# A change to a kernel

A Trainium2 kernel in Tile for eight cores. Each change is traced through the code before it is run; then its result is given, and at the end why.

## The inputs

From the reference program:

~~~python
D_MODEL = 1024
BATCH = 1
SEQ = 512
DEPTH = 1
CHUNK = 64
D_MIX = D_MODEL
RET_WIDTH = D_MIX // 2
RET_HEADS = 4
RET_HEAD_DIM = RET_WIDTH // RET_HEADS
POOL_WIDTH = D_MIX - RET_WIDTH
POOL_WINDOWS = (2, 4, 8, 16)
POOL_GROUPS = len(POOL_WINDOWS)
POOL_GROUP_WIDTH = POOL_WIDTH // POOL_GROUPS
D_IN = 4 * RET_WIDTH + POOL_WIDTH
ROPE_BASE = 10000.0
N_EXPERTS = 32
TOP_K = 4
D_FF_EXPERT = D_MODEL
SWIGLU_LIMIT = 7.0
SWIGLU_ALPHA = 1.702
MOE_BLOCK = 128
EPS = 1e-6
kernel_name = "hybrid_retention_pool_moe_block"
_drawn_inputs = setup_float32
def setup_float32(seed: int = 0) -> dict:
    key = jax.random.key(0)
    ks = jax.random.split(key, 16)
    f32 = jnp.float32
    L, E, D, F = DEPTH, N_EXPERTS, D_MODEL, D_FF_EXPERT
    return {
        "x": jax.random.normal(ks[0], (BATCH, SEQ, D), f32),
        "norm_mix_w": 1.0 + 0.02 * jax.random.normal(ks[1], (L, D), f32),
        "w_in": jax.random.normal(ks[2], (L, D, D_IN), f32) * D ** -0.5,
        "ret_norm_w": 1.0 + 0.02 * jax.random.normal(ks[3], (L, RET_WIDTH), f32),
        "w_pool": jax.random.normal(ks[4], (L, POOL_GROUPS, POOL_GROUP_WIDTH, POOL_GROUP_WIDTH), f32) * POOL_GROUP_WIDTH ** -0.5,
        "pool_scale": 1.0 + 0.02 * jax.random.normal(ks[5], (L, POOL_WIDTH), f32),
        "w_out": jax.random.normal(ks[6], (L, D_MIX, D), f32) * D_MIX ** -0.5,
        "norm_ffn_w": 1.0 + 0.02 * jax.random.normal(ks[7], (L, D), f32),
        "w_router": jax.random.normal(ks[8], (L, D, E), f32) * D ** -0.5,
        "b_router": 0.01 * jax.random.normal(ks[9], (L, E), f32),
        "w_gu": jax.random.normal(ks[10], (L, E, D, 2 * F), f32) * D ** -0.5,
        "b_gu": 0.02 * jax.random.normal(ks[11], (L, E, 2 * F), f32),
        "w_down": jax.random.normal(ks[12], (L, E, F, D), f32) * F ** -0.5,
        "b_down": 0.02 * jax.random.normal(ks[13], (L, E, D), f32),
        "norm_final_w": 1.0 + 0.02 * jax.random.normal(ks[14], (D,), f32),
    }
def setup_float32(seed=0):
    import zlib
    import numpy as np
    out = dict(_drawn_inputs(seed))
    spreads = {}
    factors = {'ret_norm_w': 3.325, 'b_gu': 6.197, 'b_down': 7.044, 'norm_final_w': 2.87}
    for name, (base, spread) in spreads.items():
        noise = np.random.default_rng([zlib.crc32(name.encode()), seed]).standard_normal(out[name].shape)
        drawn = base * np.exp(spread * noise) if base else spread * noise
        out[name] = __import__('jax').numpy.asarray(drawn.astype(out[name].dtype))
    for name, factor in factors.items():
        out[name] = (out[name] * factor).astype(out[name].dtype)
    return out
def setup_inputs():
    return {k: jnp.asarray(v).astype(jnp.bfloat16) for k, v in setup_float32(0).items()}
~~~

## The kernel

This version passes the check below. Parts that the changes do not touch are left out, as marked.

~~~python
import numpy as np
import ml_dtypes
from concourse import bass, mybir
from concourse.libnrt import PhysicalAddress, get_dma_mask_from_physical, logical_to_physical_core_id
BF = mybir.dt.bfloat16
H16 = mybir.dt.float16
I32 = mybir.dt.int32
F32 = mybir.dt.float32
AF = mybir.ActivationFunctionType
OP = mybir.AluOpType
G8 = [list(range(8))]
EPS = 1e-6
CAP = 104
NWU, NWD, NW2 = 14, 8, 8
AHEAD = 3.1
HOLD = 12
def input_shard_spec():
    e8 = ("core_a", "core_b", "hbm")
    return {
        "w_gu": (None, e8, None, None),
        "b_gu": (None, e8, None),
        "w_down": (None, e8, None, None),
    }
def _tables():
    half = 64
# ... lines 26 to 63 left out
def kernel(tc, ins, outs):
# ... lines 65 to 72 left out
    V, S, P_, TE = nc.vector, nc.scalar, nc.gpsimd, nc.tensor
    def after(inst, prev, why):
        tc.add_manual_dep(inst.ins, prev.ins.name, mybir.DependencyInfo(mybir.DependencyClass.Sync, mybir.DependencyReason.DATA), reason=why)
    with tc.sbuf_pool(name="cst", bufs=1) as cp, \
            tc.sbuf_pool(name="wu", bufs=NWU) as wup, \
            tc.sbuf_pool(name="wd", bufs=NWD) as wdp:
        def T(shape, dt, name):
            return cp.tile(shape, dt, name=name)
# ... lines 81 to 89 left out
        def A(shape, dt, name):
            return ap.tile(shape, dt, name=name)
# ... lines 92 to 111 left out
        wfn = A([128, 512], BF, "wfn")
        wfl = T([128, 512], BF, "wfl")
        bdn = T([32, 1024], BF, "bdn")
        wo = A([128, 2, 1024], BF, "wo")
# ... lines 116 to 124 left out
        chain, held = [], []
        def paced(out, in_):
            i = D(out=out, in_=in_)
            if held:
                after(i, held.pop(), "the gates go first")
            ahead = 0.0
            for prev, us in chain[::-1]:
                ahead += us
                if ahead >= AHEAD:
                    after(i, prev, "load pacing")
                    break
            chain.append((i, max(0.2, np.prod(out.shape) * 2 / 330e3)))
        def load_win(b):
            D(out=win[b][:], in_=w_in[0, bass.ds(s * 512, 512), bass.ds(h * 128 + b * 512, 128)].rearrange("(j p) c -> p j c", p=128))
        def load_x(u):
            st = s if u == 0 else s1
            D(out=xa[:, 2 * u:2 * u + 2], in_=x[0, bass.ds(st * 256, 256), bass.ds(s * 512, 512)].rearrange("(a p) c -> p a c", p=128))
        load_x(0)
# ... lines 143 to 161 left out
        def late_small():
            paced(nrow[:, 0], ins["norm_ffn_w"][0:1, :])
            paced(nrow[:, 1], ins["norm_final_w"][:].rearrange("(o c) -> o c", o=1))
            paced(br[:], ins["b_router"][0:1, :])
            paced(bgr[:], ins["b_gu"][0].rearrange("e (b p) -> (e b) p", p=128))
        wu, wd = {}, {}
        seq = []
        for e in range(4):
            seq += [("u", e, g, gl) for g in range(4) for gl in range(2)]
            seq += [("q" if e == 3 else "d", e, g, 0) for g in range(4)]
        pools = {}
        def ring(kd, e, g, gl):
            i = g * 2 + gl
            return pools["late"] if (kd == "u" and ((e == 1 and i >= 6) or (e == 2 and i < NW2 - 2))) else wup
        def load(n):
            for _ in range(n):
                if not seq:
                    return
                kd, e, g, gl = seq.pop(0)
                if kd == "d":
                    t = wdp.tile([128, 2, 1024], BF, name="wd")
                    src = ins["w_down"][0, e, g * 256:g * 256 + 256, :].rearrange("(j p) c -> p j c", p=128)
                    wd[e, g] = t
                else:
                    t = ring(kd, e, g, gl).tile([128, 8, 256], BF, name="wu")
                    src = ins["w_gu"][0, e] if kd == "u" else ins["w_down"][0, e]
                    c0 = gl * 1024 + g * 256
                    src = src[:, c0:c0 + 256].rearrange("(j p) c -> p j c", p=128)
                    if kd == "u":
                        wu[e, g, gl] = t
                    else:
                        wd[e, g] = t
                nj = src.shape[1] // 2
# ... lines 195 to 210 left out
        NX = (776, 1152)
# ... lines 212 to 218 left out
        def route(src, dst, node):
            a, b = (logical_to_physical_core_id(k, node, trn_type="TRN2") for k in (src, dst))
            return get_dma_mask_from_physical(a, b), PhysicalAddress.from_phys(b)
        def swap(i):
            for arm in tc.SwitchCoreId([mybir.EngineType.Pool], n=256):
                me, node = arm.logical, arm.node_id_4
                eng, to = route(me, me ^ 1, node)
                cc.remote_dma(rcvt[i][:], sndt[i][:], remote_sem=sems[9 + i], pid=to.pnc, routing_id=to.rid, dma_engine_mask=eng)
                cc.wait_inc(sems[9 + i], bin(route(me ^ 1, me, node)[0]).count("1"), acquire=[rcvt[i][:]])
        def bcast(n, dst, src, **kw):
            return cc.remote_dma_broadcast_einops(dst, src, remote_sem=sems[n], **kw)
        cols = T([128, 4], F32, "cols")
        cols2 = T([128, 2], F32, "cols2")
        bgc = T([128, 64], F32, "bgc")
        x1h = T([128, 512], BF, "x1h")
        x1l = T([128, 512], BF, "x1l")
# ... lines 235 to 237 left out
        V.tensor_copy(out=identb[:], in_=ident)
# ... lines 239 to 242 left out
        banks = [pp.tile([128, 512], F32, name=f"bank{i}") for i in range(6)]
        if True:
# ... lines 245 to 247 left out
            def ps():
                turn[0] += 1
                return banks[turn[0] % 6]
            def tp(dt):
                return pt.tile([128, 512], F32, name="tp")[:].bitcast(dt)
            def heat(n, bank=4):
                for i in range(n):
                    TE.matmul(banks[bank][:], warm[:, 0:128], warm[:], start=True, stop=True)
# ... lines 256 to 269 left out
            rrow = A([128, 256], F32, "rrow")
            nwb = cols[:].unsqueeze(2).broadcast_to([128, 4, 128])
            msnd = snd[0][:, 768:776].bitcast(F32)
            mrcv = rcv[0][:, 768:776].bitcast(F32)
            tps = {}
            def square(t):
                S.activation(out=sqd[:, 0:512], in_=xa[:, t], func=AF.Square, accum_out=msnd[:, (t + 2) % 4:(t + 2) % 4 + 1])
            def turn_x(u):
                tps[u] = tp(BF)
                for a in range(2):
                    for j in range(4):
                        c0 = (a * 4 + j) * 128
                        TE.transpose(tps[u][:, c0:c0 + 128], xa[:, 2 * u + a, j * 128:j * 128 + 128], identb[:])
            def evac_x(u):
                for a in range(2):
                    c0 = u * 256 + a * 128
                    V.tensor_copy(out=xT[:, :, c0:c0 + 128], in_=tps[u][:, a * 512:a * 512 + 512].rearrange("p (j c) -> p j c", j=4))
            def fold(b, eng=P_):
                eng.tensor_tensor(out=wn[b][:, 0:2], in0=win[b][:, 0:2], in1=nwb[:, 0:2], op=OP.mult)
                V.tensor_tensor(out=wn[b][:, 2:4], in0=win[b][:, 2:4], in1=nwb[:, 2:4], op=OP.mult)
            def norm_rows():
                for i, dst in enumerate((wfn, wfl)):
                    acc = ps()
                    for hf in range(2):
                        TE.matmul(acc[hf * 64:hf * 64 + 64, :], ones[0:1, 0:64], nrow[:, i, hf * 512:hf * 512 + 512],
                                  start=True, stop=True, tile_position=(0, hf * 64))
                    S.copy(out=dst[:], in_=acc[:])
# ... lines 297 to 300 left out
            def proj_T(acc, b, c0, n):
                for j in range(4):
                    TE.matmul(acc[:, 0:n], wn[b][:, j, :], xT[:, j, c0:c0 + n], start=j == 0, stop=j == 3)
            def rope_apply(acc, c0, n, dst, nm, rope=rope):
                c = A([128, n], F32, nm + "c")
                r = A([128, n], F32, nm + "s")
                sl = slice(c0, c0 + n)
                V.tensor_tensor(out=c[:], in0=acc[:, sl], in1=rope[:, 0, sl], op=OP.mult)
                V.tensor_tensor(out=r[0:64], in0=acc[64:128, sl], in1=rope[64:128, 1, sl], op=OP.mult)
                V.tensor_tensor(out=r[64:128], in0=acc[0:64, sl], in1=rope[0:64, 1, sl], op=OP.mult)
                V.tensor_tensor(out=dst, in0=c[:], in1=r[:], op=OP.add)
            def natural(acc, b, tiles):
                for t in tiles:
                    for j in range(4):
                        TE.matmul(acc[:, t * 128:t * 128 + 128], xT[:, j, t * 128:t * 128 + 128], wn[b][:, j, :], start=t + j == 0, stop=j == 3, skip_group_check=True)
# ... lines 316 to 323 left out
            def score(m):
                acc = tp(F32)
                n0 = 128 if m == 1 else 0
                TE.matmul(acc[:, n0:256], kT[:, m * 128:m * 128 + 128], qT[:, n0:256], start=True, stop=True)
                V.scalar_tensor_tensor(out=sT[:, m, n0:256], in0=acc[:, n0:256], scalar=rstd[:, m:m + 1], in1=mask[m], op0=OP.mult, op1=OP.mult)
# ... lines 329 to 336 left out
            heat(2)
            def add(acc, c0, n, src):
                TE.matmul(acc[:, c0:c0 + n], identb[:], src, start=False, stop=True, skip_group_check=True)
            proj_T(lacc, 1, 256, 256)
# ... lines 341 to 347 left out
            S.copy(out=rope[64:128, 0], in_=rope[0:64, 0])
            V.tensor_scalar(out=rope[64:128, 1], in0=rope[0:64, 1], scalar1=-1.0, scalar2=None, op0=OP.mult)
            natural(vacc, 2, (0, 1, 2, 3))
            S.copy(out=snd[1][:, 0:256], in_=vacc[:, 256:512])
# ... lines 352 to 358 left out
            S.copy(out=snd[1][:, 1024:1152], in_=pacc[:, 128:256])
            add(kacc, 0, 256, rcv[0][:, 0:256])
            add(lacc, 0, 256, rcv[0][:, 256:512])
            add(qacc, 0, 256, rcv[0][:, 512:768])
            kosb = A([128, 256], F32, "kosb")
            S.copy(out=kosb[:], in_=lacc[:, 0:256])
            V.tensor_tensor(out=ms[:, 0:2], in0=msnd[:, 2:4], in1=mrcv[:, 0:2], op=OP.add)
            V.tensor_tensor(out=ms[:, 2:4], in0=msnd[:, 0:2], in1=mrcv[:, 2:4], op=OP.add)
            S.activation(out=lnm[:], in_=ms[:], func=AF.Ln, bias=epsc[:], scale=1.0 / 1024)
            S.activation(out=rstd[:], in_=lnm[:], func=AF.Exp, scale=-0.5)
            S.activation(out=mse[:], in_=lnm[:], func=AF.Exp)
            rope_apply(kacc, 0, 256, kT[:, 0:256], "k")
            for t in range(2):
                V.tensor_scalar(out=dg[:, t], in0=ident, scalar1=rstd[:, t:t + 1], scalar2=None, op0=OP.mult)
            rope_apply(qacc, 0, 256, qT[:], "q")
            V.tensor_tensor(out=rstd[:, 2:4], in0=rstd[:, 2:4], in1=tab[:, 896:898], op=OP.mult)
            swap(1)
            c_, r_ = A([128, 256], F32, "lc"), A([128, 256], F32, "ls")
            P_.tensor_tensor(out=c_[:], in0=kosb[:], in1=rope[:, 0, 256:512], op=OP.mult)
            P_.tensor_tensor(out=r_[0:64], in0=kosb[64:128], in1=rope[64:128, 1, 256:512], op=OP.mult)
            P_.tensor_tensor(out=r_[64:128], in0=kosb[0:64], in1=rope[0:64, 1, 256:512], op=OP.mult)
            P_.tensor_tensor(out=kT[:, 256:512], in0=c_[:], in1=r_[:], op=OP.add)
            for t in range(2):
                P_.tensor_scalar(out=dge[:, t], in0=identb[:], scalar1=mse[:, t:t + 1], scalar2=EPS, op0=OP.mult, op1=OP.mult)
# ... lines 383 to 387 left out
            score(1)
            add(vacc, 0, 512, rcv[1][:, 0:512])
            for t in range(4):
                S.activation(out=v[:, t], in_=vacc[:, t * 128:t * 128 + 128], func=AF.Copy, scale=rstd[:, t:t + 1])
            add(gacc, 0, 256, rcv[1][:, 512:768])
            add(pacc, 0, 256, rcv[1][:, 768:1024])
            add(pacc, 384, 128, rcv[1][:, 1024:1152])
            V.tensor_tensor(out=gw[:], in0=gacc[:, 0:256], in1=rrow[:], op=OP.mult)
            score(2)
            score(3)
            S.activation(out=sg[:], in_=gw[:], func=AF.Exp, scale=-1.0)
            for t in (0, 1, 3):
                S.activation(out=p[:, t], in_=pacc[:, t * 128:t * 128 + 128], func=AF.Copy, scale=rstd[:, t:t + 1])
            pc2 = tp(BF)
            TE.transpose(pc2[:, 0:2], small2[:], identb[0:2, 0:2])
            V.tensor_copy(out=cols2[:], in_=pc2[:, 0:2])
            oT = banks[0]
            for m in range(4):
                n0 = 128 if m == 1 else 0
                TE.matmul(oT[:, n0:256], v[:, m], sT[:, m, n0:256], start=m == 0, stop=m == 3, skip_group_check=True)
            pq = banks[1]
# ... lines 409 to 411 left out
            TE.matmul(pq[:, 128:256], p[:, 0], band[1], start=False, stop=True)
            S.activation(out=osq, in_=oT[:, 0:256], func=AF.Square)
            V.tensor_copy(out=pl, in_=pq[:, 0:256])
            V.tensor_scalar(out=sg[:], in0=sg[:], scalar1=1.0e18, scalar2=None, op0=OP.min)
            oms = banks[2]
            for t in range(2):
# ... lines 418 to 421 left out
            heat(2, 5)
            S.activation(out=orr[:], in_=oms[:, 0:256], func=AF.Ln)
            S.activation(out=sg[:], in_=sg[:], func=AF.Ln, bias=one1[:])
            V.scalar_tensor_tensor(out=orr[:], in0=orr[:], scalar=0.5, in1=sg[:], op0=OP.mult, op1=OP.add)
            S.activation(out=mine[:, 1], in_=pm[:, 0:256], func=AF.Copy, scale=cols2[:, 0:1])
            V.scalar_tensor_tensor(out=gw[:], in0=gw[:], scalar=cols2[:, 1:2], in1=oT[:, 0:256], op0=OP.mult, op1=OP.mult)
            S.activation(out=orr[:], in_=orr[:], func=AF.Exp, scale=-1.0)
            V.tensor_tensor(out=mine[:, 0], in0=gw[:], in1=orr[:], op=OP.mult)
            par = A([128, 2, 1024], H16, "par")
            accs = [banks[1], banks[3], banks[5], banks[4]]
            for kd in (1, 0):
                for a in range(2):
                    for hf in range(2):
                        acc = accs[a * 2 + hf]
                        TE.matmul(acc[:], mine[:, kd, a * 128:a * 128 + 128], wo[:, kd, hf * 512:hf * 512 + 512], start=kd == 1, stop=kd == 0)
                        if kd == 0 and hf == 0:
                            S.copy(out=par[:, a, 0:512], in_=acc[:])
                        elif kd == 0:
# ... lines 440 to 446 left out
            TE.transpose(bt[:, 0:64], bgr[:], identb[0:64, 0:64])
            bv = bgc[:].rearrange("p (e g k f) -> p e k g f", e=4, g=4, k=2)
            bs = bt[:, 0:64].rearrange("p (e k g f) -> p e k g f", e=4, k=2, g=4)
            for e in range(4):
                V.tensor_copy(out=bv[:, e, 0], in_=bs[:, e, 0])
                V.tensor_scalar(out=bv[:, e, 1], in0=bs[:, e, 1], scalar1=1.0, scalar2=None, op0=OP.add)
            x1 = A([128, 512], F32, "x1")
            x1p = ps()
            blocks = [(hf, sg_) for hf in range(2) for sg_ in range(2)]
            TE.matmul(x1p[:], identb[:], xo[:], start=True, stop=False, skip_group_check=True)
            for a in range(2):
                for b, (hf, sg_) in enumerate(blocks):
                    c0 = (sg_ * 2 + a) * 32
                    TE.matmul(x1p[b * 32:b * 32 + 32, :], con[:, 3, c0:c0 + 32], mrec[:, a, hf * 512:hf * 512 + 512],
                              start=False, stop=a == 1, tile_position=(0, b * 32), skip_group_check=True)
            sq = sqd[:, 0:512]
            ssq = A([128, 1], F32, "ssq")
            S.activation(out=sq, in_=x1p[:], func=AF.Square, accum_out=ssq[:])
            V.tensor_copy(out=x1[:], in_=x1p[:])
            mp = ps()
            TE.matmul(mp[:, 0:1], hsum[:], ssq[:], start=True, stop=True)
            r1 = A([128, 1], F32, "r1")
            S.activation(out=r1[:], in_=mp[:, 0:1], func=AF.Ln, bias=epsc[:])
            S.activation(out=r1[:], in_=r1[:], func=AF.Exp, scale=-0.5)
            h2 = A([128, 512], H16, "h2")
            V.scalar_tensor_tensor(out=h2[:], in0=x1[:], scalar=r1[:], in1=wfn[:], op0=OP.mult, op1=OP.mult)
# ... lines 473 to 485 left out
            top = A([64, 8], F32, "top")
            V.max(out=top[:], in_=lg[0:64, 0:32])
            nmx = A([64, 1], F32, "nmx")
            V.tensor_scalar(out=nmx[:], in0=top[:, 0:1], scalar1=-1.0, scalar2=None, op0=OP.mult)
            ex = A([64, 32], F32, "ex")
            last_exp = S.activation(out=ex[:], in_=lg[0:64, 0:32], func=AF.Exp, bias=nmx[:])
            after(S.preload_act_table_set("sigmoid_and_others"), last_exp, "table order")
            gm = A([64, 32], F32, "gm")
# ... lines 494 to 496 left out
            gates = A([64, 32], H16, "gates")
            gates_i = V.tensor_scalar(out=gates[:], in0=gm[:], scalar1=gs[:], scalar2=None, op0=OP.mult)
            chain.clear()
            held.extend([gates_i] * 4)
# ... lines 501 to 512 left out
            xb = x1
            V.tensor_tensor(out=xb[:], in0=x1[:], in1=bd[:], op=OP.add)
            S.copy(out=x1h[:], in_=xb[:])
            P_.tensor_tensor(out=x1l[:], in0=xb[:], in1=x1h[:], op=OP.subtract)
            mk = A([128, 4, 4], BF, "mk")
            V.tensor_scalar(out=mk[:], in0=gsel[:], scalar1=0.0, scalar2=None, op0=OP.is_gt)
            rk = ps()
            rk3 = rk[:, 0:16].rearrange("p (j e) -> p j e", j=4)
            TE.matmul(rk3, tri, mk[:], start=True, stop=False)
            for j in range(3):
                TE.matmul(rk3[:, j + 1:4, :], ones[:], mk[:, j:j + 1, :].broadcast_to([128, 3 - j, 4]), start=False, stop=j == 2)
            ct = ps()
            for j in range(4):
                TE.matmul(ct[:, 0:4], ones[:], mk[:, j, :], start=j == 0, stop=j == 3)
            heat(4, 3)
            V.tensor_tensor(out=rank[:], in0=rk3, in1=mk[:], op=OP.mult)
            V.tensor_scalar(out=cnt[:], in0=ct[0:1, 0:4], scalar1=1.0, scalar2=float(CAP), op0=OP.max, op1=OP.min)
            V.tensor_reduce(out=most[:, 0:1], in_=ct[:, 0:4], op=OP.max, axis=mybir.AxisListType.X)
        ms_cm.__exit__(None, None, None)
        pa_cm.__exit__(None, None, None)
        with tc.sbuf_pool(name="wu2", bufs=NW2) as wup2, tc.sbuf_pool(name="pb", bufs=2) as bp, tc.sbuf_pool(name="pt2", bufs=1) as ap2, \
                tc.manual_schedule(engines={mybir.EngineType.PE, mybir.EngineType.Activation, mybir.EngineType.DVE}):
            pools["late"] = wup2
            load(NW2 + 4)
            selp, upp, dnp = banks[0:2], banks[2:4], banks[4:6]
            GT, Y, regs = {}, {}, {}
            def reg(e):
                n = TE.value_load(cnt[0:1, e:e + 1], min_val=1, max_val=CAP)
                regs[e] = TE.shape_register(e)
                TE.move_shape([regs[e]], [[(1, n)]])
            def dyn(apx, e):
                return apx.shape_from_register(regs[e]) if e in regs else apx
            onehot = {}
            def plan(e):
                Pm = bp.tile([128, 4, CAP], BF, name="P")
                V.tensor_tensor(out=Pm[:], in0=iota[:, 0:CAP].unsqueeze(1).broadcast_to([128, 4, CAP]),
                                in1=rank[:, :, e].unsqueeze(2).broadcast_to([128, 4, CAP]), op=OP.is_equal)
                Pg = bp.tile([128, 4, CAP], H16, name="Pg")
                P_.tensor_tensor(out=Pg[:], in0=Pm[:],
                                 in1=gsel[:, :, e].unsqueeze(2).broadcast_to([128, 4, CAP]), op=OP.mult)
                onehot[e] = (Pm, Pg)
            def select(e):
                Pm = onehot[e][0]
                xg = bp.tile([128, 8, CAP], BF, name="xg")
                for q in range(2):
                    acc = selp[q]
                    for kb in range(4):
                        for j in range(4):
                            TE.matmul(dyn(acc[:, kb * CAP:kb * CAP + CAP], e), h2all[:, j, q, kb * 128:kb * 128 + 128],
                                      dyn(Pm[:, j, :], e), start=j == 0, stop=j == 3)
                    S.copy(out=xg[:, q * 4:q * 4 + 4, :].rearrange("p a b -> p (a b)"), in_=acc[:, 0:4 * CAP])
                return xg
            def up_mm(e, g, xg, fill):
                a3 = upp[g % 2][:, 0:4 * CAP].rearrange("p (a b) -> p a b", a=4)
                for gl in range(2):
                    for f in range(2):
                        for j in range(8):
                            TE.matmul(dyn(a3[:, gl * 2 + f, :], e), wu[e, g, gl][:, j, f * 128:f * 128 + 128], dyn(xg[:, j, :], e),
                                      start=j == 0, stop=j == 7)
                        if fill:
                            fill.pop(0)()
                load(2)
                t4 = bp.tile([128, 4, CAP], BF, name="t4")
                sg_ = bp.tile([128, 2, CAP], BF, name="sig")
                bias = bgc[:, e * 16 + g * 4:e * 16 + g * 4 + 4].unsqueeze(2).broadcast_to([128, 4, CAP])
                V.tensor_tensor(out=t4[:], in0=a3, in1=bias, op=OP.add)
                V.tensor_scalar(out=t4[:, 0:2], in0=t4[:, 0:2], scalar1=7.0, scalar2=None, op0=OP.min)
                sgi = S.activation(out=sg_[:], in_=t4[:, 0:2], func=AF.Sigmoid, scale=1.702)
                return t4, sg_, sgi
            def up_mid(t4):
                V.tensor_scalar(out=t4[:, 2:4], in0=t4[:, 2:4], scalar1=8.0, scalar2=-6.0, op0=OP.min, op1=OP.max)
                V.tensor_tensor(out=t4[:, 2:4], in0=t4[:, 2:4], in1=t4[:, 0:2], op=OP.mult)
            def up(e, xg, fill):
                act = bp.tile([128, 8, CAP], BF, name="act")
                prev = None
                def flush():
                    pt4, psg, pg = prev
                    V.tensor_tensor(out=act[:, pg * 2:pg * 2 + 2, :], in0=pt4[:, 2:4], in1=psg[:], op=OP.mult)
                for g in range(4):
                    t4, sg_, sgi = up_mm(e, g, xg, fill)
                    if prev:
                        flush()
                    up_mid(t4)
                    if g == 1 and e < 3:
                        plan(e + 1)
                    prev = (t4, sg_, g)
                flush()
                return act, sgi
            def gtrans(e):
                Pg = onehot[e][1]
                gt_ = tp(H16)
                for j in range(4):
                    TE.transpose(gt_[0:CAP, j * 128:j * 128 + 128], Pg[:, j, :], ident)
                g_ = T([CAP, 4, 128], H16, f"GT{e}")
                S.copy(out=g_[:].rearrange("p a b -> p (a b)"), in_=gt_[0:CAP, 0:512])
                GT[e] = g_
            def down(e, act):
                yt = bp.tile([128, 8, CAP], BF, name="yt")
                for f0, f1 in ((0, 6), (6, 8)):
                    for b in range(2):
                        for f in range(f0, f1):
                            for d in range(4):
                                db = b * 4 + d
                                TE.matmul(dyn(dnp[b][:, d * CAP:d * CAP + CAP], e), wd[e, f // 2][:, f % 2, db * 128:db * 128 + 128],
                                          dyn(act[:, f, :], e), start=f + d == 0, stop=f == 7, skip_group_check=True)
                for b in range(2):
                    S.copy(out=yt[:, b * 4:b * 4 + 4, :].rearrange("p a b -> p (a b)"), in_=dnp[b][:, 0:4 * CAP])
                load(4)
                return yt
            def ytrans(e, yt):
                yp = tp(BF)
                for db in range(8):
                    TE.transpose(yp[0:CAP, db * 128:db * 128 + 128], yt[:, db, :], identb[:])
                y = T([CAP, 1024], BF, f"y{e}")
                V.tensor_copy(out=y[:], in_=yp[0:CAP, :])
                Y[e] = y
            def scatter(n, es):
                hf, j = n // 4, n % 4
                acc = pt.tile([128, 512], F32, name="tp")
                dst = part0[:, j, hf * 512:hf * 512 + 512]
                ident_add = es == (2,) and j % 2
                if ident_add:
                    TE.matmul(acc[:], identb[:], dst, start=True, stop=False)
                for i, e in enumerate(es):
                    TE.matmul(acc[:], GT[e][:, j, :], Y[e][:, hf * 512:hf * 512 + 512], start=i == 0 and not ident_add, stop=i == len(es) - 1)
                if es == (2,) and not ident_add:
                    V.tensor_tensor(out=dst, in0=acc[:], in1=dst, op=OP.add)
                elif j % 2:
                    S.copy(out=dst, in_=acc[:])
                else:
                    V.tensor_copy(out=dst, in_=acc[:])
            def where(q):
                hf, c = q // 2, q % 2
                return hf, slice(hf * 64, hf * 64 + 64), slice(c * 256, c * 256 + 256), fins[c]
            def pre(q):
                hf, rows, cs, fin = where(q)
                for i, t in enumerate((x1h, x1l)):
                    TE.matmul(fin[rows, 0:256], identb[:, rows], t[:, cs], start=i == 0, stop=False, tile_position=(0, hf * 64))
            fins = selp
            part0 = ap2.tile([128, 4, 1024], BF, name="part0")
            plan(0)
            reg(0)
            xg = select(0)
            yts = {}
            for e in range(4):
                nop = lambda: None
                warm_up = lambda: [TE.matmul(upp[0][:], warm[:, 0:128], warm[:], start=True, stop=True) for _ in range(3)]
                sc = [lambda n=n: scatter(n, (0, 1) if e == 2 else (2,)) for n in range(8)]
                if e == 0:
                    fill = []
                elif e == 1:
                    fill = [nop] * 3 + [lambda: ytrans(0, yts[0])]
                elif e == 2:
                    fill = [nop] * 3 + [lambda: ytrans(1, yts[1]), nop] + sc
                else:
                    scatter(0, (2,))
                    scatter(1, (2,))
                    fill = []
                    for c in sc[2:]:
                        fill += [nop, c]
                    fill = fill[1:] + [lambda q=q: pre(q) for q in range(4)] + [warm_up]
                act, sgi = up(e, xg, fill)
                if e == 1:
                    im = bcast(11, mosts[:], most[:], repeat="R p f -> S p R f")
                    cc.wait_inc(sems[11], im, acquire=[mosts[:]])
                    V.tensor_reduce(out=peak[:], in_=mosts[0:1, :, 0], op=OP.max, axis=mybir.AxisListType.X)
                if e < 3:
                    reg(e + 1)
                    xg = select(e + 1)
                    gtrans(e)
                    if e == 2:
                        gtrans(3)
                    yts[e] = down(e, act)
                if e == 2:
                    ytrans(2, yts[2])
            sq2 = ap2.tile([128, 512], BF, name="sq2")
            s2 = ap2.tile([128, 4], F32, name="s2")
            V.memset(s2[:], 0.0)
            scb = [[pt.tile([128, 512], F32, name="tp") for _ in range(2)], upp]
            mp = dnp[0]
            def finish(q, inc):
                cc.wait_inc(sems[3 + q], inc, acquire=[rec[q][:]])
                hf, rows, cs, fin = where(q)
                for j in range(4):
                    TE.matmul(fin[rows, 0:256], con[:, 4 + j // 2, (j % 2) * 64:(j % 2) * 64 + 64], rec[q][:, j, :],
                              start=False, stop=j == 3, tile_position=(0, hf * 64))
                S.activation(out=sq2[rows, cs], in_=fin[rows, 0:256], func=AF.Square, accum_out=s2[rows, q:q + 1])
            parts, incs = {}, {}
            def dn_mm(q, fs):
                for f in fs:
                    TE.matmul(dnp[q % 2][0:CAP, 0:256], act[:, f, :], wd[3, q][:, f, :], start=f == 0, stop=f == 7)
            def combine(q):
                yq = bp.tile([CAP, 256], BF, name="yq")
                S.copy(out=yq[:], in_=dnp[q % 2][0:CAP, 0:256])
                return yq
            def send(q, yq):
                part = bp.tile([128, 4, 256], BF, name="part")
                cq = slice(q * 256, q * 256 + 256)
                for b in range(2):
                    bank = scb[q % 2][b]
                    b3 = bank[:].rearrange("p (a c) -> p a c", a=2)
                    ident_add = b == 0 and q == 3
                    if ident_add:
                        TE.matmul(b3, identb[:], part0[:, 0:2, cq], start=True, stop=False, skip_group_check=True)
                    for jj in range(2):
                        TE.matmul(b3[:, jj], GT[3][:, b * 2 + jj, :], yq[:], start=jj == 0 and not ident_add, stop=jj == 1, skip_group_check=True)
                    if ident_add:
                        i = S.copy(out=part[:, 0:2, :], in_=b3)
                    else:
                        V.tensor_tensor(out=part[:, 2 * b:2 * b + 2, :], in0=b3, in1=part0[:, 2 * b:2 * b + 2, cq], op=OP.add)
                if q == 3:
                    after(S.preload_act_table_set("natural_log_exp_and_others"), i, "table order")
                incs[q] = bcast(3 + q, rec[q][:], part[:], rearrange="R (S p) j f -> S (R p) j f", sizes={"S": 8})
            dn_mm(0, range(6))
            dn_mm(0, (6, 7))
            yq0 = combine(0)
            dn_mm(1, range(8))
            yq1 = combine(1)
            send(0, yq0)
            dn_mm(2, range(8))
            yq2 = combine(2)
            send(1, yq1)
            dn_mm(3, range(8))
            yq3 = combine(3)
            send(2, yq2)
            send(3, yq3)
            def total(q):
                TE.matmul(mp[:, 0:1], hsum[:], s2[:, q:q + 1], start=q == 0, stop=q == 3)
            finish(0, incs[0])
            finish(1, incs[1])
            total(0)
            finish(2, incs[2])
            total(1)
            finish(3, incs[3])
            total(2)
            total(3)
            r_ = T([128, 1], F32, "r2")
            S.activation(out=r_[:], in_=mp[:, 0:1], func=AF.Ln, bias=epsc[:])
            S.activation(out=r_[:], in_=r_[:], func=AF.Exp, scale=-0.5)
            fo = T([128, 512], BF, "fo")
            for c in range(2):
                cs = slice(c * 256, c * 256 + 256)
                V.scalar_tensor_tensor(out=fo[:, cs], in0=fins[c][:, 0:256], scalar=r_[:], in1=wfl[:, cs], op0=OP.mult, op1=OP.mult)
        for arm in tc.SwitchCoreId([mybir.EngineType.Pool], n=256):
            me, node = arm.logical, arm.node_id_4
            root, rank_ = me - me % 8, me % 8
            mask_, to = route(me, root, node)
            for c in range(2):
                cc.remote_dma(fall[c][:, rank_, :], fo[:, c * 256:c * 256 + 256], remote_sem=sems[7 + c],
                              pid=to.pnc, routing_id=to.rid, dma_engine_mask=mask_)
            if rank_ == 0:
                n = sum(bin(route(root + k, root, node)[0]).count("1") for k in range(8))
                for c in range(2):
                    cc.wait_inc(sems[7 + c], n, acquire=[fall[c][:]])
        for c in range(2):
            for hf in range(2):
                eng = nc.sync if hf == 0 else nc.scalar
                c0 = hf * 512 + c * 256
                eng.dma_start(out=out[0, :, c0:c0 + 256].rearrange("(q r) c -> q r c", r=8), in_=fall[c][hf * 64:hf * 64 + 64])
        cm.__exit__(None, None, None)
        top_load = nc.values_load(peak[0:1, 0:1], min_val=0, max_val=512)
        with tc.If(top_load > CAP, preferred_fallthrough_block=True):
            with tc.sbuf_pool(name="over", bufs=1) as op_:
                def O(shape, dt, name):
                    return op_.tile(shape, dt, name=name)
                hT, ac, ov = O([128, 8, 512], BF, "hT"), O([128, 8, 512], BF, "ac"), O([128, 4, 1024], BF, "ov")
                wt = O([128, 8, 1024], BF, "wt")
                xl, lin, sgm = (O([128, 512], BF, n) for n in ("oxl", "olin", "osg"))
                gm = O([128, 4], F32, "ogm")
                rec2, every = O([128, 4, 1024], BF, "rec2"), O([128, 8, 512], BF, "every")
                V.memset(ov[:], 0.0)
                pool_, dnb, mp2 = banks[2:4], banks[5], banks[4]
                for kb in range(8):
                    tr = pt.tile([128, 512], F32, name="tp")[:].bitcast(H16)
                    for j in range(4):
                        TE.transpose(tr[:, j * 128:j * 128 + 128], h2all[:, j, kb // 4, kb % 4 * 128:kb % 4 * 128 + 128], ident)
                    V.tensor_copy(out=hT[:, kb], in_=tr[:, 0:512])
                for e in range(4):
                    V.scalar_tensor_tensor(out=gm[:], in0=rank[:, :, e], scalar=float(CAP), in1=gsel[:, :, e], op0=OP.is_gt, op1=OP.mult)
                    for g in range(4):
                        w4 = wt[:, :, g % 2 * 512:g % 2 * 512 + 512].rearrange("p k (a c) -> p k a c", a=2)
                        for gl in range(2):
                            c0 = gl * 1024 + g * 256
                            D(out=w4[:, :, gl], in_=ins["w_gu"][0, e][:, c0:c0 + 256].rearrange("(j p) c -> p j c", p=128))
                        for f in range(2):
                            for gl in range(2):
                                for kb in range(8):
                                    TE.matmul(pool_[gl][:], w4[:, kb, gl, f * 128:f * 128 + 128], hT[:, kb], start=kb == 0, stop=kb == 7)
                            b0 = e * 16 + g * 4 + f
                            V.tensor_scalar(out=xl[:], in0=pool_[0][:], scalar1=bgc[:, b0:b0 + 1], scalar2=7.0, op0=OP.add, op1=OP.min)
                            V.tensor_scalar(out=lin[:], in0=pool_[1][:], scalar1=bgc[:, b0 + 2:b0 + 3], scalar2=8.0, op0=OP.add, op1=OP.min)
                            S.activation(out=sgm[:], in_=xl[:], func=AF.Sigmoid, scale=1.702)
                            V.scalar_tensor_tensor(out=lin[:], in0=lin[:], scalar=-6.0, in1=xl[:], op0=OP.max, op1=OP.mult)
                            V.tensor_tensor(out=ac[:, g * 2 + f], in0=lin[:], in1=sgm[:], op=OP.mult)
                    D(out=wt[:], in_=ins["w_down"][0, e].rearrange("(f p) c -> p f c", p=128))
                    for j in range(4):
                        for hf in range(2):
                            for f in range(8):
                                TE.matmul(dnb[:], ac[:, f, j * 128:j * 128 + 128], wt[:, f, hf * 512:hf * 512 + 512], start=f == 0, stop=f == 7)
                            dst = ov[:, j, hf * 512:hf * 512 + 512]
                            V.scalar_tensor_tensor(out=dst, in0=dnb[:], scalar=gm[:, j:j + 1], in1=dst, op0=OP.mult, op1=OP.add)
                with tc.collective(replica_groups=G8, shared_outs=[rec2[:], every[:]], sems=2) as c2:
                    n = c2.remote_dma_broadcast_einops(rec2[:], ov[:], remote_sem=c2.sems[0], rearrange="R (S p) j f -> S (R p) j f", sizes={"S": 8})
# ... lines 816 to 818 left out
                    for c in range(2):
                        cs = slice(c * 256, c * 256 + 256)
                        for hf in range(2):
                            rows = slice(hf * 64, hf * 64 + 64)
                            c0 = hf * 512 + c * 256
                            for j in range(4):
                                TE.matmul(dnb[rows, 0:256], con[:, 4 + j // 2, (j % 2) * 64:(j % 2) * 64 + 64], rec2[:, j, c0:c0 + 256],
                                          start=j == 0, stop=j == 3, tile_position=(0, hf * 64))
                        V.tensor_copy(out=y2[:, cs], in_=dnb[:, 0:256])
                        V.tensor_tensor(out=y2[:, cs], in0=y2[:, cs], in1=banks[c][:, 0:256], op=OP.add)
                    S.activation(out=ac[:, 0], in_=y2[:], func=AF.Square, accum_out=s3[:])
                    TE.matmul(mp2[:, 0:1], hsum[:], s3[:], start=True, stop=True)
                    S.activation(out=r_[:], in_=mp2[:, 0:1], func=AF.Ln, bias=epsc[:])
                    S.activation(out=r_[:], in_=r_[:], func=AF.Exp, scale=-0.5)
                    V.scalar_tensor_tensor(out=fo[:], in0=y2[:], scalar=r_[:], in1=wfl[:], op0=OP.mult, op1=OP.mult)
                    n = c2.remote_dma_broadcast_einops(every[:], fo[:], remote_sem=c2.sems[1], repeat="R p f -> S p R f")
                    c2.wait_inc(c2.sems[1], n, acquire=[every[:]])
                for hf in range(2):
                    D(out=out[0, :, hf * 512:hf * 512 + 512].rearrange("(q r) c -> q r c", r=8), in_=every[hf * 64:hf * 64 + 64])
        pst_cm.__exit__(None, None, None)
        psum_cm.__exit__(None, None, None)
~~~

## The check

Each version is built for the chip and then run in the instruction-level simulator with its race detector on. The run must end, and the outputs must be finite and agree with the reference within bounds. A version can fail by a data race, a semaphore race, a deadlock, NaN or inf, wrong values, a read of memory that it has not written, or a refusal by the build. The simulator fills memory that was never written with NaN and refuses most reads of bytes that still belong to an earlier tile. Tile gives a tile its slot at its first write; tiles of one tag take their slots in the order in which the code first writes them, while other ready work may be reordered; a deadlock over slots is found when the kernel is built.

## Change 1, to the kernel above

~~~diff
--- before.py
+++ after.py
@@ -589,6 +589,11 @@
                     pt4, psg, pg = prev
                     V.tensor_tensor(out=act[:, pg * 2:pg * 2 + 2, :], in0=pt4[:, 2:4], in1=psg[:], op=OP.mult)
                 for g in range(4):
+                    if e == 3 and g == 3:
+                        flush()
+                        prev = None
+                        sgi = up_last(xg, fill, act)
+                        break
                     t4, sg_, sgi = up_mm(e, g, xg, fill)
                     if prev:
                         flush()
@@ -596,8 +601,31 @@
                     if g == 1 and e < 3:
                         plan(e + 1)
                     prev = (t4, sg_, g)
-                flush()
+                if prev:
+                    flush()
                 return act, sgi
+            def up_last(xg, fill, act):
+                t4 = bp.tile([128, 4, CAP], BF, name="t4")
+                sg_ = bp.tile([128, 2, CAP], BF, name="sig")
+                bias = bgc[:, 60:64].unsqueeze(2).broadcast_to([128, 4, CAP])
+                for gl in range(2):
+                    a3 = upp[1 - gl][:, 0:2 * CAP].rearrange("p (a b) -> p a b", a=2)
+                    for f in range(2):
+                        for j in range(8):
+                            TE.matmul(dyn(a3[:, f, :], 3), wu[3, 3, gl][:, j, f * 128:f * 128 + 128], dyn(xg[:, j, :], 3),
+                                      start=j == 0, stop=j == 7)
+                        if fill:
+                            fill.pop(0)()
+                    half = t4[:, gl * 2:gl * 2 + 2]
+                    V.tensor_tensor(out=half, in0=a3, in1=bias[:, gl * 2:gl * 2 + 2], op=OP.add)
+                    if gl == 0:
+                        V.tensor_scalar(out=half, in0=half, scalar1=7.0, scalar2=None, op0=OP.min)
+                        sgi = S.activation(out=sg_[:], in_=half, func=AF.Sigmoid, scale=1.702)
+                        V.tensor_tensor(out=sg_[:], in0=half, in1=sg_[:], op=OP.mult)
+                    else:
+                        V.tensor_scalar(out=half, in0=half, scalar1=8.0, scalar2=-6.0, op0=OP.min, op1=OP.max)
+                        V.tensor_tensor(out=act[:, 6:8, :], in0=half, in1=sg_[:], op=OP.mult)
+                return sgi
             def gtrans(e):
                 Pg = onehot[e][1]
                 gt_ = tp(H16)
@@ -670,7 +698,7 @@
                     fill = []
                     for c in sc[2:]:
                         fill += [nop, c]
-                    fill = fill[1:] + [lambda q=q: pre(q) for q in range(4)] + [warm_up]
+                    fill = fill[1:] + [lambda q=q: pre(q) for q in range(4)]
                 act, sgi = up(e, xg, fill)
                 if e == 1:
                     im = bcast(11, mosts[:], most[:], repeat="R p f -> S p R f")
@@ -697,7 +725,8 @@
                     TE.matmul(fin[rows, 0:256], con[:, 4 + j // 2, (j % 2) * 64:(j % 2) * 64 + 64], rec[q][:, j, :],
                               start=False, stop=j == 3, tile_position=(0, hf * 64))
                 S.activation(out=sq2[rows, cs], in_=fin[rows, 0:256], func=AF.Square, accum_out=s2[rows, q:q + 1])
-            parts, incs = {}, {}
+            parts = [ap2.tile([128, 4, 256], BF, name=f"sendp{q}") for q in range(4)]
+            incs = {}
             def dn_mm(q, fs):
                 for f in fs:
                     TE.matmul(dnp[q % 2][0:CAP, 0:256], act[:, f, :], wd[3, q][:, f, :], start=f == 0, stop=f == 7)
@@ -706,7 +735,7 @@
                 S.copy(out=yq[:], in_=dnp[q % 2][0:CAP, 0:256])
                 return yq
             def send(q, yq):
-                part = bp.tile([128, 4, 256], BF, name="part")
+                part = parts[q]
                 cq = slice(q * 256, q * 256 + 256)
                 for b in range(2):
                     bank = scb[q % 2][b]
@@ -724,9 +753,10 @@
                     after(S.preload_act_table_set("natural_log_exp_and_others"), i, "table order")
                 incs[q] = bcast(3 + q, rec[q][:], part[:], rearrange="R (S p) j f -> S (R p) j f", sizes={"S": 8})
             dn_mm(0, range(6))
+            dn_mm(1, range(4))
             dn_mm(0, (6, 7))
             yq0 = combine(0)
-            dn_mm(1, range(8))
+            dn_mm(1, range(4, 8))
             yq1 = combine(1)
             send(0, yq0)
             dn_mm(2, range(8))
@@ -738,21 +768,26 @@
             send(3, yq3)
             def total(q):
                 TE.matmul(mp[:, 0:1], hsum[:], s2[:, q:q + 1], start=q == 0, stop=q == 3)
+            fw = ap2.tile([128, 512], F32, name="fw")
+            def weigh(c):
+                cs = slice(c * 256, c * 256 + 256)
+                V.tensor_tensor(out=fw[:, cs], in0=fins[c][:, 0:256], in1=wfl[:, cs], op=OP.mult)
             finish(0, incs[0])
             finish(1, incs[1])
             total(0)
             finish(2, incs[2])
+            weigh(0)
             total(1)
             finish(3, incs[3])
+            weigh(1)
             total(2)
             total(3)
             r_ = T([128, 1], F32, "r2")
             S.activation(out=r_[:], in_=mp[:, 0:1], func=AF.Ln, bias=epsc[:])
             S.activation(out=r_[:], in_=r_[:], func=AF.Exp, scale=-0.5)
             fo = T([128, 512], BF, "fo")
-            for c in range(2):
-                cs = slice(c * 256, c * 256 + 256)
-                V.scalar_tensor_tensor(out=fo[:, cs], in0=fins[c][:, 0:256], scalar=r_[:], in1=wfl[:, cs], op0=OP.mult, op1=OP.mult)
+            V.tensor_scalar(out=fo[:, 0:256], in0=fw[:, 0:256], scalar1=r_[:], scalar2=None, op0=OP.mult)
+            S.activation(out=fo[:, 256:512], in_=fw[:, 256:512], func=AF.Copy, scale=r_[:])
         for arm in tc.SwitchCoreId([mybir.EngineType.Pool], n=256):
             me, node = arm.logical, arm.node_id_4
             root, rank_ = me - me % 8, me % 8
~~~

### Trace

1. The hunks in order.
 - `up`: at `e == 3 and g == 3` it flushes g=2, clears `prev`, calls `up_last` and breaks. The closing flush becomes conditional.
 - `up_last`: new. It uses tags `t4` and `sig`, `upp[1]` for gl=0, `upp[0]` for gl=1, `bgc[:, 60:64]`, `wu[3, 3, gl]` and `act[:, 6:8]`. It has no `load(2)`.
 - `fill` for e=3 loses `warm_up`.
 - `parts`: four `ap2` tiles `sendp0..3` replace the `bp` tag `part`.
 - `dn_mm(1, ...)` is split, with f 0–3 before `dn_mm(0, (6, 7))`.
 - Tail: new `fw` (F32, 512 columns) and `weigh(c)`. `fo` is made from `fw`, half on VectorE and half on ScalarE.

2. Dropped `load(2)`: can a weight stay unloaded? `seq` has 4×8+4×4 = 48 entries. Printed calls before up_last are `load(NW2 + 4)` = 12, fifteen `up_mm` calls × 2 = 30, and three `down` calls × 4 = 12, together 54. Since 54 ≥ 48 even with no earlier load, `seq` is already empty and the dropped call had nothing to do. `wu[3,3,*]` and `wd[3,0..3]` exist by then.

3. Fill arithmetic. `sc[2:]` gives 12 entries, `fill[1:]` leaves 11, and four `pre` make 15. Each g pops four: g=0..2 take indices 0–11, so `pre(0)` runs at the end of g=2. `up_last` pops indices 12–14, which are `pre(1)`, `pre(2)`, `pre(3)`, and its fourth pop is guarded by `if fill`. All four `pre` calls precede any `finish`. `warm_up` only wrote junk to `upp[0]`, which `send(1)` starts afresh with `start=jj == 0`.

4. Closure and flush order. At g=3, `prev` holds g=2. `flush()` writes `act[:, 4:6]`, then `prev = None` and `if prev` skips the second flush. `sgi` is bound by the call. `up_last` is defined before the e-loop calls it. Activation columns 0–5 come from flushes of g=0,1,2, and 6–7 from `up_last`; none is missed or doubled.

5. Slots of `t4` and `sig` (two each). For e=3, g=0 and g=2 share one slot, g=1 and the new g=3 tile the other. The last reader of g=1's tiles is the flush run during g=2, earlier in VectorE's order than the first write in `up_last`. Is there a cycle over slots? The release precedes the request, so none arises here.

6. PSUM in `up_last`. Widths are 2×104 = 208 fp32, 832 bytes, inside one bank. For gl=0, `upp[1]` was last read by g=1's bias add. For gl=1, `upp[0]` was last read by g=2's bias add. Both reads lie earlier in the code on tracked tiles. In each bank f=0 finishes its eight matmuls before f=1's `start` clears bits, so no partial sum is lost; the Trainium skill's PSUM page says such a start clears bits, not data, over the bank and its written quadrants. VectorE reads `upp[1]` while TensorE fills `upp[0]`, which are different banks.

7. Columns n..103 when register 3 holds n < 104. The matmul writes n columns, and VectorE reads all 104. Could NaN come in? The `upp` tiles are old `banks` that held full-width phase products and the earlier experts' results, so the leftovers are finite data of the same tile. Column 0–207 of both banks was written in g=0..2 and by earlier experts. The surplus rows of y meet `GT[3]` rows that are zero beyond the count, as a one-hot of rank requires. Reordering the product to gate×sigmoid first, then the linear part clamped to [-6, 8], keeps it bounded by 7 on the high side and finite below.

8. Mathematics of the split. `bias` starts at 3·16+3·4 = 60, with columns 60–61 for the gate and 62–63 for the linear part. The gate gets min 7, sigmoid(1.702·), then the product in `sg_`. The linear part gets min 8, max -6, times `sg_`. This is the old formula with one bf16 rounding moved. The in-place `sg_` write overlaps its input exactly, and the sigmoid-to-multiply dependency is a tracked tile access. Shapes are all [128, 2, 104].

9. `dn_mm` split. `dnp[0]` has an open group (f 0–5) while `dnp[1]` starts with f 0–3. These are separate banks, so the second `start` leaves the first group's bits alone. Then f 6–7 close `dnp[0]`, and f 4–7 close `dnp[1]`; `start=f == 0` and `stop=f == 7` each occur once per q. `act[:, 0:4]` is ready since the g=1 flush. The S copies of e=2's `down` precede as readers of both banks.

10. `sendp` tiles. Formerly `send(2)` waited for broadcast 0 to release `part`'s slot. That wait goes, as does the q=3 wait on broadcast 1. Does anything else rest on it? Destinations `rec[q]` and semaphores `sems[3+q]` are distinct per q, and `finish(q)` waits on its own increment. Each `sendp` is filled in both halves b=0,1 before its `bcast`. No source is rewritten, so in-flight reads are safe. `yq` still cycles two slots: yq2 takes yq0's after `send(0)`'s matmuls.

11. Space. `part` took 2×2048 = 4096 bytes; `sendp` takes 8192 and `fw` 2048, so the growth is 6144 bytes per partition. The large rings are 57344+32768+32768 bytes, and visible `bp` and `ap2` tiles add roughly 30 KB, but much of `cst` is left out, so the total cannot be formed. This remains a modest open risk of refusal.

12. `weigh`. `where(q)` maps c = q%2, so `fins[0]` gets rows 0–63 from `finish(0)` and 64–127 from `finish(2)`; `weigh(0)` comes after `finish(2)`. `fins[1]` is complete after `finish(3)`, and `weigh(1)` follows it. ScalarE's Square on `fins[0]` and VectorE's read touch one bank. The Trainium skill's PSUM page names even read against read as a collision, but Tile serializes any same-bank pair on two engines within a tensor. `finish(3)` on `fins[1]` meanwhile is another bank.

13. Tail operands. `r_` is [128,1] F32, legal as a VectorE pointer scalar and as an ACTIVATE scale. `fw` is SBUF, fully written by the two `weigh` calls before either reader. ScalarE's Copy is among the cheap functions present in every table set. (fins·wfl)·r equals the old product up to fp32 rounding. The overflow branch reads raw `banks[c]`, which `weigh` does not modify, and rewrites all of `fo`.

14. `fo` now has two writers, on disjoint columns: VectorE 0–255 and ScalarE 256–511. `remote_dma` for c=0 and c=1 reads those slices through tracked accesses, so the sends wait for the right writer.

15. Weighing: no fault was followed to a failure. The riskiest new access is `weigh(0)` reading `fins[0]` beside ScalarE's Square; the bank tracking and its place after `finish(2, incs[2])` close it. Second is the 6 KB growth that cannot be summed. The forecast is that the version should pass.

Verdict before the run: it passes the check (chance of passing: 82 in 100).

### Result

The version passed the check.

## Why change 1 passed

A near version deadlocked:

~~~text
concourse.bass_interp.DeadlockException: Deadlock detected!
Tile part0_2930 (needed by I-2956, InstTensorTensor from kernel.py::751) is waiting for a slot of tag 'part0' (without tag= or offset=, a tile's tag is its name) of pool 'pt2' (bufs=1); all of that tag's slots are held by part0_1688.
If the tiles on a line above must be live at the same time, raise bufs= for their tag or give some of them another tag.
Core 0, ins I-2959, InstTensorTensor from kernel.py::751 deadlocked waiting for instruction I-2956, InstTensorTensor from kernel.py::751 to start in instruction I-2959
[cut]
~~~

From that version to this one:

~~~diff
--- before.py
+++ after.py
@@ -726,5 +726,5 @@
                               start=False, stop=j == 3, tile_position=(0, hf * 64))
                 S.activation(out=sq2[rows, cs], in_=fin[rows, 0:256], func=AF.Square, accum_out=s2[rows, q:q + 1])
-            parts = [ap2.tile([128, 4, 256], BF, name=f"part{q}") for q in range(4)]
+            parts = [ap2.tile([128, 4, 256], BF, name=f"sendp{q}") for q in range(4)]
             incs = {}
             def dn_mm(q, fs):
~~~

The change moves the four send buffers from `bp` into `ap2`, a pool with `bufs=1` that already holds `part0 = ap2.tile([128, 4, 1024], BF, name="part0")`. Without `tag=` or `offset=`, a tile's tag is its name, and tiles of one tag in one pool share its slots; the message itself states the first half. `name=f"sendp{q}"` gives tags `sendp0` to `sendp3`, which no other printed `ap2` tile uses, so each buffer has its own slot.

The near version differs only in `name=f"part{q}"`. At q=0 that yields a second `part0` in `pt2`. The message says that `part0_2930` waits for the single slot, held by `part0_1688`. Counted from the header of the hunk above, line 751 is the buffer's first write, `V.tensor_tensor(out=part[:, 2 * b:2 * b + 2, :], in0=b3, in1=part0[:, 2 * b:2 * b + 2, cq], op=OP.add)` in `send(0)`, the InstTensorTensor I-2956 of the message. That instruction reads the older `part0`, and `send(1)` to `send(3)` read it again. The old tile cannot be released before its readers run, and the first of them needs its slot.

Before the change `part` lived in `bp` under its own tag, so no clash existed. The removed wait of `send(2)` on broadcast 0 is harmless: no `sendp` buffer is rewritten.

On a chip. No chip run of this version is shown, and a pass in the simulator leaves that open.

The trace in hindsight. The forecast was right, but the line that the near version turns on was never tested: step 10 clears the `sendp` buffers by semaphores and rewrites without comparing their names with `part0` in the same pool.

Step 7: "Column 0–207 of both banks was written in g=0..2" is false; the `dyn` matmuls write only n of each 104 columns. Its bound of 7 holds for gate×sigmoid alone; with a linear part of up to 8 the product can come near 56, which is still finite. Before the experts, the printed full-width writers that name `banks[3]` are `heat(4, 3)` and `accs`; `oms[:, 0:256]`, read by the Ln, covers 208 columns of `banks[2]`, its writer left out.

Step 11: "roughly 30 KB" is the old figure; the visible `bp` and `ap2` tiles now take 16832 + 19472 = 36304 bytes. Its total rested on left-out lines. The pass settles the space doubt for the build.

To carry over. When tiles move into another Tile pool or get generated names, compare each resulting name with every tag in that pool. With `bufs=1`, a new tile whose first write reads the old tile of the same tag deadlocks at build.
